# A change to a kernel

A Trainium2 kernel in Tile. Each change is traced through the code before it is run; then its result is given, and at the end why.

## The inputs

From the reference program:

~~~python
D_MODEL = 2048
BATCH = 1
SEQ = 256
DEPTH = 1
MEM_LEN = 256
D_MIX = 2 * D_MODEL
GM_WIDTH = D_MODEL // 2 * 2 // 2 * 2 // 2
GM_WIDTH = D_MIX // 2
GM_GROUPS = 4
GM_CHUNK = 128
SSM_WIDTH = D_MIX - GM_WIDTH
SSM_HEADDIM = 64
SSM_HEADS = SSM_WIDTH // SSM_HEADDIM
SSM_GROUPS = 8
SSM_STATE = 128
SSM_CONV = 4
SSM_CHUNK = 128
SSM_CONV_CH = SSM_WIDTH + 2 * SSM_GROUPS * SSM_STATE
IN_COLS = 2 * GM_WIDTH + SSM_WIDTH + SSM_CONV_CH + SSM_HEADS
XA_HEADS = 4
XA_HEADDIM = D_MODEL // XA_HEADS
D_FF = 5632
EPS = 1e-6
kernel_name = "hybrid_gmlp_ssd_macaron_memxattn"
_drawn_inputs = setup_inputs
def setup_inputs(seed: int = 0) -> dict:
    key = jax.random.key(seed)
    ks = jax.random.split(key, 32)
    f32 = jnp.float32
    def nrm(k, shape, scale):
        return jax.random.normal(k, shape, f32) * scale
    def gain(k, shape):
        return 1.0 + 0.1 * jax.random.normal(k, shape, f32)
    L = DEPTH
    dt0 = jnp.exp(jax.random.uniform(ks[12], (L, SSM_HEADS), f32) * (np.log(0.1) - np.log(0.001)) + np.log(0.001))
    dt_bias = dt0 + jnp.log(-jnp.expm1(-dt0))
    return {
        "x": nrm(ks[0], (BATCH, SEQ, D_MODEL), 1.0),
        "mem": nrm(ks[1], (BATCH, MEM_LEN, D_MODEL), 1.0),
        "ffn1_norm": gain(ks[2], (L, D_MODEL)),
        "ffn1_w_gu": nrm(ks[3], (L, D_MODEL, 2 * D_FF), D_MODEL ** -0.5),
        "ffn1_w_down": nrm(ks[4], (L, D_FF, D_MODEL), D_FF ** -0.5),
        "mix_norm": gain(ks[5], (L, D_MODEL)),
        "w_in": nrm(ks[6], (L, D_MODEL, IN_COLS), D_MODEL ** -0.5),
        "gm_v_norm": gain(ks[7], (L, GM_WIDTH)),
        "gm_w_s": nrm(ks[8], (L, GM_GROUPS, GM_CHUNK, GM_CHUNK), GM_CHUNK ** -0.5),
        "gm_b_s": gain(ks[9], (L, GM_GROUPS, GM_CHUNK)),
        "ssm_conv_w": nrm(ks[10], (L, SSM_CONV, SSM_CONV_CH), SSM_CONV ** -0.5),
        "ssm_conv_b": nrm(ks[11], (L, SSM_CONV_CH), 0.02),
        "ssm_dt_bias": dt_bias,
        "ssm_a_log": jnp.log(jax.random.uniform(ks[13], (L, SSM_HEADS), f32, 1.0, 16.0)),
        "ssm_d": gain(ks[14], (L, SSM_HEADS)),
        "ssm_norm": gain(ks[15], (L, SSM_WIDTH)),
        "w_out": nrm(ks[16], (L, D_MIX, D_MODEL), D_MIX ** -0.5),
        "xa_norm": gain(ks[17], (L, D_MODEL)),
        "mem_norm": gain(ks[18], (L, D_MODEL)),
        "xa_w_q": nrm(ks[19], (L, D_MODEL, D_MODEL), D_MODEL ** -0.5),
        "xa_w_kv": nrm(ks[20], (L, D_MODEL, 2 * D_MODEL), D_MODEL ** -0.5),
        "xa_w_o": nrm(ks[21], (L, D_MODEL, D_MODEL), D_MODEL ** -0.5),
        "ffn2_norm": gain(ks[22], (L, D_MODEL)),
        "ffn2_w_gu": nrm(ks[23], (L, D_MODEL, 2 * D_FF), D_MODEL ** -0.5),
        "ffn2_w_down": nrm(ks[24], (L, D_FF, D_MODEL), D_FF ** -0.5),
        "final_norm": gain(ks[25], (D_MODEL,)),
    }
def setup_inputs(seed=0):
    import zlib
    import numpy as np
    out = dict(_drawn_inputs(seed))
    spreads = {}
    factors = {'ssm_conv_b': 3.972, 'xa_norm': 7.312, 'mem_norm': 5.096, 'ffn2_norm': 6.719}
    for name, (base, spread) in spreads.items():
        noise = np.random.default_rng([zlib.crc32(name.encode()), seed]).standard_normal(out[name].shape)
        drawn = base * np.exp(spread * noise) if base else spread * noise
        out[name] = __import__('jax').numpy.asarray(drawn.astype(out[name].dtype))
    for name, factor in factors.items():
        out[name] = (out[name] * factor).astype(out[name].dtype)
    return out
~~~

## The kernel

This version passes the check below. Parts that the changes do not touch are left out, as marked.

~~~python
from contextlib import ExitStack
import concourse.bass as bass
import concourse.tile as tile
from concourse import mybir
from concourse.masks import make_identity
from concourse._compat import with_exitstack
F32 = mybir.dt.float32
F32R = mybir.dt.float32r
U16 = mybir.dt.uint16
AF = mybir.ActivationFunctionType
ALU = mybir.AluOpType
AX = mybir.AxisListType
PSUM = bass.MemoryType.PSUM
DRAM = bass.MemoryType.DRAM
P = 128
D = 2048
S = 256
NT = S // P
DFF = 5632
GM = 2048
SSM = 2048
HEADS = 32
HD = 64
GROUPS = 8
REP = HEADS // GROUPS
CONV = 4
XH = 4
XD = D // XH
EPS = 1e-6
BIG = 3.0e38
NC = 512
KG = 4
KP = 2
LOG1P_TERMS = 9
C_FFN1, C_MIX, C_SSM, C_XA, C_MEM, C_FFN2 = (16 * i for i in range(6))
C_CW = 96
C_CB = C_CW + 128
C_GB = C_CB + 32
N_COLS = C_GB + 4
@with_exitstack
def hybrid_layer(ctx: ExitStack, tc: tile.TileContext, x, xt, mem, memt, w_gu1, w_dn1, w_in, w_s, w_out,
                 w_q, w_kv, w_o, w_gu2, w_dn2, cols, rows, gm_vn, fin, out):
    nc = tc.nc
    const = ctx.enter_context(tc.tile_pool(name="const", bufs=1))
    wraw = ctx.enter_context(tc.tile_pool(name="wraw", bufs=3))
    whigh = ctx.enter_context(tc.tile_pool(name="whigh", bufs=3))
    wlow = ctx.enter_context(tc.tile_pool(name="wlow", bufs=2))
    wsum = ctx.enter_context(tc.tile_pool(name="wsum", bufs=1))
    wshigh = ctx.enter_context(tc.tile_pool(name="wshigh", bufs=1))
    wslow = ctx.enter_context(tc.tile_pool(name="wslow", bufs=1))
    big = ctx.enter_context(tc.tile_pool(name="big", bufs=12))
    tmp = ctx.enter_context(tc.tile_pool(name="tmp", bufs=6))
    small = ctx.enter_context(tc.tile_pool(name="small", bufs=2))
    mm = ctx.enter_context(tc.tile_pool(name="mm", bufs=8, space=PSUM))
    dram = ctx.enter_context(tc.tile_pool(name="dram", bufs=1, space=DRAM))
    steps, put_off = [0], []
    def pe(ins):
        return tc.keep_in_program_order(ins)
    def matmul(out, lhsT, rhs, start=False, stop=False):
        return pe(nc.tensor.matmul(out, lhsT=lhsT, rhs=rhs, start=start, stop=stop))
    def transpose(out, in_, identity):
        return pe(nc.tensor.transpose(out=out, in_=in_, identity=identity))
    def later(fn, by=1, bankless=False):
        put_off.append((steps[0] + by, len(put_off), fn, bankless))
    def step(shut=False, of=1):
        steps[0] += of
        for job in sorted(put_off, key=lambda j: j[:2]):
            if job[0] <= steps[0] and (job[3] or not shut):
                put_off.remove(job)
                job[2]()
    def slot(shape, dtype, name):
        return big.tile(shape, dtype, name=name, tag="slot")
    def half_k(dtype, name):
        return tmp.tile([P, NC], dtype, name=name, tag="t2k")
    def side(name):
        return mm.tile([P, NC], F32, name=name, tag="bank")
    h = [const.tile([P, NT, NC], F32, name=f"h{n}") for n in range(4)]
    x_v = x.rearrange("(t p) d -> p t d", p=P)
    def x_load(i, queue=nc.sync):
        c = i * KP * P
        queue.dma_start(out=h[c // NC][:, :, c % NC:c % NC + KP * P], in_=x_v[:, :, c:c + KP * P])
    def turned_load(w, i, queue, to=None):
        to = half_k(F32, "turned").rearrange("p (k s) -> p k s", k=KP) if to is None else to
        queue.dma_start(out=to, in_=w[i * KP * P:(i + 1) * KP * P, :].rearrange("(k p) s -> p k s", p=P))
        return to
    x_turned = {0: turned_load(xt, 0, nc.scalar)}
    col = const.tile([P, N_COLS], F32, name="col")
    nc.sync.dma_start(out=col[:, :C_MIX], in_=cols[:, :C_MIX])
    x_turned[2] = turned_load(xt, 2, nc.scalar)
    warm = const.tile([P, 1], F32, name="warm")
    nc.vector.memset(warm, 0.0)
    nc.scalar.activation(warm, warm, AF.Silu)
    rowb = const.tile([P, 3, HEADS], F32, name="rowb")
    ident = const.tile([P, P], F32, name="ident")
    make_identity(nc, ident)
    ones = const.tile([P, P], F32, name="ones")
    nc.gpsimd.memset(ones, 1.0)
    neghalf = const.tile([P, NT], F32, name="neghalf")
    nc.gpsimd.memset(neghalf, -0.5)
    pair = const.tile([2 * HEADS, HEADS], F32, name="pair")
    nc.gpsimd.tensor_tensor(out=pair, in0=ident[:2 * HEADS, :HEADS], in1=ident[:2 * HEADS, HEADS:2 * HEADS], op=ALU.add)
    PLAIN = {(0, 0): 0, (0, 1): 1, (1, 0): 2, (1, 1): 3}
    FOR_SUMS = {(0, 0): 0, (1, 0): 1, (1, 1): 2, (0, 1): 3}
    def behind(instructions):
        order = ExitStack()
        for ins in instructions:
            order.enter_context(tc.issue_after(ins))
        return order
    last_load = []
    def from_dram(lined=True, **kw):
        with behind(last_load if lined and planned else ()):
            ins = nc.sync.dma_start(**kw).ins
        if lined:
            last_load[:] = [ins]
    def load(w, r0, cs, at, fine=False):
        raw = wraw.tile([P, 2 * KP, NC], F32, name="raw")
        rows = w[r0:r0 + KP * P, :]
        if at is PLAIN and cs[1] == cs[0] + NC:
            from_dram(out=raw.rearrange("p (k j) n -> p k j n", j=2), in_=rows[:, cs[0]:cs[0] + 2 * NC].rearrange(
                "(k p) (j n) -> p k j n", p=P, j=2))
# ... lines 121 to 135 left out
    def plan(w, r0, cs, kinds, order=None):
        for i in order or range(len(kinds)):
            planned.append((w, r0 + i * KP * P, cs, FOR_SUMS if kinds[i] == "S" else PLAIN))
    def weights(w, r0, cs, at):
        key = id(w), r0, cs
        raw = ready.pop(key) if key in ready else load(w, r0, cs, at)
        if planned and planned[0][0] is w and planned[0][1:3] == (r0, cs):
            planned.pop(0)
            for item in planned[:2]:
                if (id(item[0]), *item[1:3]) not in ready:
                    ready[id(item[0]), item[1], item[2]] = load(*item)
        return raw
    last_cast = []
    def high(pool, x, n):
        t = pool.tile([P, 2 * KP, NC], F32R, name="hi")
        with behind(last_cast):
            last_cast[:] = [nc.scalar.copy(out=t[:, :n], in_=x[:, :n]).ins]
        return t
    last_split = []
    def split_op(**kw):
        with behind(last_split):
            last_split[:] = [nc.vector.tensor_tensor(**kw).ins]
    def low(pool, x, hi, n):
        t = pool.tile([P, 2 * KP, NC], F32R, name="lo")
        split_op(out=t[:, :n], in0=x[:, :n], in1=hi[:, :n].bitcast(F32), op=ALU.subtract)
        return t
    def split(raw, fine=False):
        if not fine:
            hi = high(whigh, raw, 2 * KP)
            return hi, low(wlow, raw, hi, 2 * KP)
        hi = whigh.tile([P, 2 * KP, NC], F32R, name="hi")
        lo = wlow.tile([P, 2 * KP, NC], F32R, name="lo")
        for b in range(2 * KP):
            nc.scalar.copy(out=hi[:, b], in_=raw[:, b])
            split_op(out=lo[:, b], in0=raw[:, b], in1=hi[:, b].bitcast(F32), op=ALU.subtract)
        return hi, lo
    def split_sums(raw):
        t = wsum.tile([P, 4, NC], F32, name="sum")
        split_op(out=t[:, 0:2], in0=raw[:, 0:3:2], in1=raw[:, 3:4].broadcast_to([P, 2, NC]), op=ALU.add)
        split_op(out=t[:, 2], in0=t[:, 0], in1=raw[:, 2], op=ALU.add)
        split_op(out=t[:, 3], in0=t[:, 2], in1=raw[:, 1], op=ALU.add)
        hi = high(whigh, raw, 3)
        lo = low(wlow, raw, hi, 3)
        thi = high(wshigh, t, 4)
        tlo = low(wslow, t, thi, 4)
        return [(hi[:, i], lo[:, i]) for i in range(3)] + [(thi[:, i], tlo[:, i]) for i in range(4)]
    def proj_tok(w, r0, xts, cs, evac, kts=D // P):
        n = kts // KP
        ps = {}
        for i in range(n):
# ... lines 186 to 189 left out
            for t, k in order:
                if t not in ps:
                    ps[t] = [side("acc") for _ in range(2)]
                kt = i * KP + k
                xt = xts[kt // KG][:, kt % KG, :]
                xh, xl = xt[:, t * P:(t + 1) * P], xt[:, S + t * P:S + (t + 1) * P]
                first, last = kt == 0, kt == n * KP - 1
# ... lines 197 to 204 left out
    SOWN = {"m2": (2, 1), "m3": (7, 2), "m4": (3, 6)}
    SHARED = {"m1": (0, 0), "m6": (6, 5), "m5": (5, 3), "m7": (4, 4)}
    HOME = {(0, 0): "m2", (0, 1): "m3", (1, 0): "m4", (1, 1): "c11"}
    def tokens(x, k, t=None):
        f, n = (0, NT) if t is None else (t, 1)
        if len(x.shape) == 4:
            return tuple(x[:, i, 2 * k + f:2 * k + f + n].rearrange("p f s -> p (f s)") for i in range(2))
        return tuple(x[:, k, i * S + f * P:i * S + (f + n) * P] for i in range(2))
    def proj_sum(w, r0, xps, kinds, cs, mid, evac, order=None, fine=0, by_token=False):
# ... lines 214 to 218 left out
        def product(name, pairs, stop):
            start = name not in banks
            if start:
                banks[name] = side("acc")
            seq = [x for ah, al, bh, bl in pairs for x in ((ah, bh), (ah, bl), (al, bh))]
            for m, (a, b) in enumerate(seq):
                matmul(banks[name], a, b, start=start and m == 0, stop=stop and m == len(seq) - 1)
        def last_two():
            splits = []
# ... lines 228 to 238 left out
        for m, i in enumerate(order):
            end = m == n - 1
            if by_token and m == n - 2:
                assert kinds[i] == kinds[order[-1]] == "C"
                last_two()
# ... lines 244 to 246 left out
            if sums:
# ... lines 248 to 252 left out
                for name in names:
                    f, b = {**SOWN, **SHARED}[name]
                    product(name, [(x[:, 0, f], x[:, 1, f], *parts[b])],
                            m == s_at[-1] if name in SHARED else end)
                    if m == s_at[-1] and name == "m7":
                        mid([banks[k] for k in ("m1", "m6", "m5", "m7")])
            else:
# ... lines 260 to 265 left out
                for a, ((t, j), ks) in enumerate(turns):
                    name = HOME[t, j]
                    product(name, [(*tokens(x, k, t), hi[:, 2 * k + j], lo[:, 2 * k + j]) for k in ks],
                            m == (c_at[-1] if name == "c11" else n - 1))
                    if end and ks[-1] == KP - 1:
                        evac(t, j, banks[name])
                    if a == len(turns) // 2 - 1:
# ... lines 273 to 276 left out
    def proj_feat(w, xts, n0):
        ps = {}
        n = D // P // (2 * KP)
        for i in range(n):
            raw = wraw.tile([P, 2 * KP, NC], F32, name="raw")
# ... lines 282 to 287 left out
            for a in range(0, len(order), 4):
                for w_part in (hi, lo):
                    for k, c in order[a:a + 4]:
                        kt = 2 * i * KP + k
                        if c not in ps:
                            ps[c] = side("acc")
                        xt = xts[kt // KG][:, kt % KG, :]
                        w_kc = w_part[:, k, c * P:(c + 1) * P]
                        if w_part is hi:
# ... lines 297 to 301 left out
    def sum_sq(ss, src):
        junk = half_k(F32, "junk")
        return nc.scalar.activation(junk, src, AF.Square, accum_out=ss)
    def rstd_of(ss, name):
        n = ss.shape[1]
        r = small.tile([P, n], F32, name=f"rstd_{name}", bufs=1)
        ms = small.tile([P, n], F32, name="ms")
        nc.vector.tensor_reduce(out=ms, in_=ss, axis=AX.X, op=ALU.add)
        nc.vector.tensor_scalar(out=ms, in0=ms, scalar1=1.0 / D, scalar2=EPS, op0=ALU.mult, op1=ALU.add)
        nc.gpsimd.tensor_tensor(out=r, in0=ms, in1=neghalf[:, :n], op=ALU.pow)
        return r
    def write_planes(srcs, n=NC):
        planes = dram.tile([len(srcs) * P, 2, n], U16, name="planes", tag="planes", bufs=4)
        for t, src in enumerate(srcs):
            halves = tmp.tile([P, 2 * n], U16, name="halves", tag="t2k")
            nc.scalar.copy(out=halves.rearrange("p (b n) -> p b n", b=2),
                           in_=src.bitcast(U16).rearrange("p (n b) -> p b n", b=2))
            nc.gpsimd.dma_start(out=planes[t * P:(t + 1) * P].rearrange("p b n -> p (b n)"), in_=halves)
        return planes
    def read_turned(to, planes, c0, n, lined=False):
        from_dram(lined, out=to, in_=planes[:, :, c0:c0 + n].rearrange("s b n -> (s b) n"), transpose=True)
    def turn_over(srcs, by, put, lined=False):
        planes = write_planes(srcs)
        def fetch(q):
            to = half_k(F32, "turned")
            read_turned(to.bitcast(U16).rearrange("p (k s) -> p k s", k=KP), planes, q * P, KP * P, lined)
            later(lambda: put(to.rearrange("p (k s) -> p k s", k=KP), q), by=by[1], bankless=True)
        for q in (0, 2):
            later(lambda q=q: fetch(q), by=by[0] + (0 if lined else q / 4), bankless=True)
    def in_turn(src, last, op, c0=None):
        if not src.tensor.name.startswith("turned") or c0 is not None and c0 < C_MIX:
            return op()
        with behind(last):
            ins = op()
        last[:] = [ins.ins]
        return ins
    def to_operand(srcs, dst, q, c0=None, of=None):
        of = q if of is None else of
        if isinstance(srcs, list):
            ps = side("tpose").rearrange("p (k s) -> p k s", k=2)
            for k in range(2):
                for t in range(NT):
                    transpose(out=ps[:, k, t * P:(t + 1) * P],
                              in_=srcs[t][:, (of + k) * P:(of + k + 1) * P], identity=ident)
        else:
            ps = srcs
        if c0 is None:
            hi = in_turn(ps, last_cast, lambda: nc.scalar.copy(out=dst[:, q:q + 2, :S], in_=ps))
# ... lines 350 to 353 left out
            for k in range(2):
                hi = in_turn(ps, last_cast, lambda k=k: nc.scalar.activation(
                    dst[:, q + k, :S], ps[:, k, :], AF.Copy, scale=scs[k]), c0)
            for k in range(2):
                lo = in_turn(ps, last_split, lambda k=k: nc.vector.scalar_tensor_tensor(
                    out=dst[:, q + k, S:], in0=ps[:, k, :], scalar=scs[k], in1=dst[:, q + k, :S].bitcast(F32),
                    op0=ALU.mult, op1=ALU.subtract), c0)
        return hi.ins, lo.ins
    def operand_later(srcs, to, name, c0=None, by=1):
        def half(q):
            if q == 0:
                to.append(slot([P, KG, 2 * S], F32R, name))
            return to_operand(srcs, to[at], q, c0)
        at = len(to) + sum(1 for o in owed if o is to)
        owed.append(to)
        def first():
            owed.remove(to)
            assert len(to) == at
            half(0)
            later(lambda: half(2), by=0)
        later(first, by)
    def operand_turned(srcs, to, name, c0=None, by=(1, 4), lined=False):
        at = len(to) + sum(1 for o in owed if o is to)
        owed.append(to)
        def put(src, q):
            if q == 0:
                owed.remove(to)
                assert len(to) == at
                to.append(slot([P, KG, 2 * S], F32R, name))
            to_operand(src, to[at], q, c0)
        turn_over(srcs, by, put, lined)
    owed = []
    class Pieces(dict):
        def __init__(self, kinds, name, donor=None):
            self.kinds, self.name, self.half, self.made, self.donor = kinds, name, None, {}, donor
            self.due = 0
        def add(self, srcs, q, c0):
            return self.put(len(self), srcs, q, c0)
        def home(self, at):
            kind, donor = self.kinds[at], self.donor
            if self.half is None and donor is not None and len(donor) == len(donor.kinds):
                self.half, donor.half = donor.half, None
            if kind == "S":
                dst = slot([P, 2, 8, P], F32R, self.name + "s")
            elif self.half is None:
                two = slot([P, 2, KP, 2 * S], F32R, self.name)
                dst, self.half = two[:, 0], two[:, 1]
            else:
                dst, self.half = self.half, None
            self[at] = dst
            return dst
        def put(self, at, srcs, q, c0):
            dst = self.home(at)
            if self.kinds[at] == "C":
                self.made[at] = to_operand(srcs, dst, 0, c0, q)
                return
            if isinstance(srcs, list):
                ps = side("tpose").rearrange("p (f s) -> p f s", f=4)
                for f in range(4):
                    k, t = divmod(f, 2)
                    transpose(out=ps[:, f], in_=srcs[t][:, (q + k) * P:(q + k + 1) * P], identity=ident)
            else:
                ps = srcs.rearrange("p k (t s) -> p (k t) s", t=NT)
            self.made[at] = self.sums(dst, ps, None if c0 is None else c0 + q)
        def sums(self, dst, ps, c0=None):
            in_sbuf = ps.tensor.name.startswith("turned")
            if not in_sbuf or c0 is not None:
                a = half_k(F32, "forms").rearrange("p (f s) -> p f s", f=4)
            if in_sbuf and c0 is None:
                a = ps
            elif c0 is None:
                nc.scalar.copy(out=a, in_=ps)
            else:
                for k in range(2):
                    in_turn(ps, last_cast, lambda k=k: nc.scalar.activation(
                        a[:, 2 * k:2 * k + 2], ps[:, 2 * k:2 * k + 2], AF.Copy, scale=col[:, c0 + k:c0 + k + 1]), c0)
            b = half_k(F32, "forms").rearrange("p (f s) -> p f s", f=4)
            in_turn(ps, last_split, lambda: nc.vector.tensor_tensor(
                out=b[:, 0:2], in0=a[:, 1:2].broadcast_to([P, 2, P]), in1=a[:, 0:4:3], op=ALU.subtract), c0)
            nc.vector.tensor_tensor(out=b[:, 2], in0=a[:, 0], in1=b[:, 1], op=ALU.subtract)
            nc.vector.tensor_tensor(out=b[:, 3], in0=a[:, 2], in1=b[:, 2], op=ALU.subtract)
            for x, f0, f1 in ((a, 0, 4), (b, 4, 8)):
                hi = in_turn(x, last_cast, lambda: nc.scalar.copy(out=dst[:, 0, f0:f1], in_=x))
                lo = nc.vector.tensor_tensor(out=dst[:, 1, f0:f1], in0=x, in1=dst[:, 0, f0:f1].bitcast(F32),
                                             op=ALU.subtract)
            return hi.ins, lo.ins
        def turn_later(self, srcs, by, c0=None, at=None, lined=False):
            if at is None:
                at = self.due
                self.due += 2
            turn_over(srcs, by, lambda to, q: self.put(at + q // 2, to, q, c0), lined)
        def later(self, srcs, c0=None, by=1):
            for q in (0, 2):
                later(lambda q=q: self.add(srcs, q, c0), by)
    class Normed:
        def __init__(self, name, c0, kinds=None, bys=None, stats_by=3):
            self.bys, self.stats_by = bys, stats_by
            self.name, self.c0 = name, c0
            self.xts = [] if kinds is None else Pieces(kinds, f"xp_{name}")
            self.ss = small.tile([P, NT, 4], F32, name=f"ss_{name}", bufs=1)
        def chunk(self, n, by=1):
            srcs = [h[n][:, t, :] for t in range(NT)]
            if n < 2 and not isinstance(self.xts, Pieces):
                operand_turned(srcs, self.xts, f"xt_{self.name}{n}", self.c0 + n * KG, (2.5 + 1.5 * n, 2.5))
                self.stats(n)
            elif isinstance(self.xts, Pieces):
                for i in (2 * n, 2 * n + 1):
                    later(lambda i=i: self.xts.put(i, srcs, i % 2 * KP, self.c0 + n * KG),
                          self.bys.get(i, by))
                later(lambda: self.stats(n), self.stats_by)
            else:
                operand_later(srcs, self.xts, f"xt_{self.name}{n}", self.c0 + n * KG, by)
                self.stats(n)
        def stats(self, n):
            for t in range(NT):
                sum_sq(self.ss[:, t, n:n + 1], h[n][:, t, :])
            if n == 3:
                self.rstd = rstd_of(self.ss, self.name)
    def axpy(y, a, x):
        return nc.vector.scalar_tensor_tensor(out=y, in0=x, scalar=a, in1=y, op0=ALU.mult, op1=ALU.add)
    def parts_of(banks):
        m1, m6, m5, m7 = banks
        a, z, y, y2 = (half_k(F32, "part") for _ in range(4))
        nc.scalar.copy(out=a, in_=m1)
        total(z, m6, a, ALU.subtract)
        total(y, m5, z)
        total(z, m7, z)
        total(y2, m7, y)
        return a, y, z, y2
    def add_sum(w, r0, xps, kinds, order, scale, done=None, each=None, by_token=False):
        for n in (0, 2):
            def mid(banks):
                m1, m6, m5, m7 = banks
                a, v, y = (half_k(F32, "part") for _ in range(3))
                nc.scalar.copy(out=a, in_=m1)
                total(v, m6, a, ALU.subtract)
                axpy(h[n][:, 0, :], scale, a)
                total(y, m5, v)
                total(v, m7, v)
                axpy(h[n + 1][:, 0, :], scale, y)
                total(y, m7, y)
                axpy(h[n][:, 1, :], -scale, v)
                axpy(h[n + 1][:, 1, :], scale, y)
            def evac(t, j, ps):
                ins = axpy(h[n + j][:, t, :], scale, ps)
                if each is not None:
                    each(n + j, t, ins)
            proj_sum(w, r0, xps, kinds[n // 2], (n * NC, (n + 1) * NC), mid, evac, order,
                     by_token=by_token and n == 2)
            if done is not None:
                done(n)
                done(n + 1)
    def total(out, a, b, op=ALU.add):
        nc.vector.tensor_tensor(out=out, in0=a, in1=b, op=op)
    GU_KINDS, GU_ORDER = "CSCSCSCC", [0, 2, 1, 4, 3, 6, 5, 7]
    FIRST_KINDS, FIRST = "CCCCCSCC", [0, 2, 4, 6, 1, 3, 5, 7]
    DN_KINDS = {5: ("CCSCSCSCCC", None), 6: ("CCCCSCCSCCSS", [0, 1, 4, 2, 7, 3, 5, 10, 6, 11, 8, 9])}
    def ffn(nrm, w_gu, w_dn, done=None, each=None, fine=0, by_token=False):
        for c_from, c_to in ((0, 5), (5, 11)):
            kinds, turn = DN_KINDS[c_to - c_from]
            hts = Pieces(kinds, "hid", nrm.xts)
            for c in range(c_from, c_to):
                m = {}
                gs = []
                def mid(banks):
                    m["m1"], m["y"], m["z"], m["y2"] = parts_of(banks)
                def evac(t, j, ps):
                    g, u = (m["z"], m["y2"]) if t else (m["m1"], m["y"])
                    if j == 0:
                        total(g, ps, g, ALU.subtract if t else ALU.add)
                        nc.scalar.activation(g, g, AF.Silu, scale=nrm.rstd[:, t:t + 1])
                        return
                    total(u, ps, u)
                    nc.vector.scalar_tensor_tensor(out=g, in0=u, scalar=nrm.rstd[:, t:t + 1], in1=g,
                                                   op0=ALU.mult, op1=ALU.mult)
                    gs.append(g)
                if c == 0:
                    proj_sum(w_gu, 0, nrm.xts, FIRST_KINDS, (c * NC, DFF + c * NC), mid, evac, FIRST, fine)
                else:
                    proj_sum(w_gu, 0, nrm.xts, GU_KINDS, (c * NC, DFF + c * NC), mid, evac, GU_ORDER)
                hts.turn_later(gs, (1, 4))
            last = c_to == 11
            add_sum(w_dn, c_from * NC, hts, (kinds, kinds), turn, 0.5, done if last else None, each if last else None,
                    last and by_token)
    BYS = {4: 1, 6: 1.5, 5: 2.5, 7: 3}
    n1 = Normed("ffn1", C_FFN1, GU_KINDS)
    def first_load(i, fine=False):
        ready[id(w_gu1), i * KP * P, (0, DFF)] = load(w_gu1, i * KP * P, (0, DFF), PLAIN, fine)
    first_load(0, True)
    first_load(2, True)
    x_turned[4] = turned_load(xt, 4, nc.sync)
    first_load(4, True)
    def x_operand(i, then=None):
        n1.xts.put(i, x_turned.pop(i), i % 2 * KP, n1.c0 + i // 2 * KG)
        if then is not None:
            x_turned[then] = turned_load(xt, then, nc.sync)
    def h_fetch(n):
        with behind(last_split):
            nc.vector.memset(h[n][:, :, 0:NC:KP * P], 0.0)
        for i in (2 * n, 2 * n + 1):
            x_load(i, nc.gpsimd)
    idle = const.tile([P, S], F32, name="idle")
    nc.vector.memset(idle, 0.0)
    def keep_busy(n):
        ps = side("idle")
        for i in range(n):
            matmul(ps[:, :S], idle[:, :P], idle, start=True, stop=True)
    keep_busy(5)
    x_operand(0)
    for i, then, by in ((2, 6, 0.5), (4, 1, 1), (6, 3, 2), (1, 5, 3), (3, 7, 4), (5, None, 5), (7, None, 6)):
        later(lambda i=i, then=then: x_operand(i, then), by=by)
    for n in range(4):
        later(lambda n=n: h_fetch(n), by=2.5 + n)
    for n in range(4):
        later(lambda n=n: n1.stats(n), by=5.5 + n / 2)
    def late_loads():
        with behind(n1.xts.made[7]):
            nc.vector.memset(col[:, C_MIX:], 0.0)
            nc.vector.memset(rowb, 0.0)
        nc.gpsimd.dma_start(out=col[:, C_MIX:], in_=cols[:, C_MIX:])
        nc.gpsimd.dma_start(out=rowb, in_=rows.rearrange("(o r) h -> o r h", o=1).broadcast_to([P, 3, HEADS]))
    later(late_loads, by=12)
    nx = Normed("mix", C_MIX)
    ffn(n1, w_gu1, w_dn1, nx.chunk, fine=3)
    misc = wsum.tile([P, 4, NC], F32, name="sum").rearrange("p a n -> p (a n)")
# ... lines 579 to 581 left out
    misc2 = wshigh.tile([P, 4, NC], F32, name="hi").rearrange("p a n -> p (a n)")
# ... lines 583 to 590 left out
    def spread_rstd():
        rb_ps = side("rb")
        for t in range(NT):
            diag = half_k(F32, "diag")
            nc.vector.tensor_scalar(out=diag[:, :P], in0=ident, scalar1=rstd[:, t:t + 1], scalar2=None, op0=ALU.mult)
            matmul(rb_ps[:, t * P:(t + 1) * P], ones, diag[:, :P], start=True, stop=True)
        nc.scalar.copy(out=rstd_b, in_=rb_ps[:, :S])
    later(spread_rstd, by=3)
    PAD = CONV - 1
# ... lines 600 to 603 left out
    def gather(ps):
        xis = []
        for q in range(2):
            low_terms = half_k(F32, "lows").rearrange("p (c s) -> p c s", c=2)
            for i in range(2):
                xi = xin[turn[0] % len(xin)]
                turn[0] += 1
                nc.scalar.copy(out=low_terms[:, i], in_=ps[2 * q + i][:, S:])
                nc.vector.tensor_tensor(out=xi[:, PAD:], in0=ps[2 * q + i][:, :S], in1=low_terms[:, i], op=ALU.add)
                xis.append(xi)
        return xis
    def conv_silu(xi, ct, out_):
        nc.vector.tensor_tensor(out=xi[:, PAD:], in0=xi[:, PAD:], in1=rstd_b, op=ALU.mult)
        acc = half_k(F32, "cacc")[:, :S]
        for k in range(CONV):
            wk = col[:, C_CW + k * 32 + ct:C_CW + k * 32 + ct + 1]
            if k == 0:
                nc.scalar.activation(acc, xi[:, :S], AF.Copy, scale=wk)
            else:
                nc.vector.scalar_tensor_tensor(out=acc, in0=xi[:, k:k + S], scalar=wk, in1=acc,
                                               op0=ALU.mult, op1=ALU.add)
        nc.scalar.activation(out_, acc, AF.Silu, bias=col[:, C_CB + ct:C_CB + ct + 1])
    raw_dt = wraw.tile([P, KG, NC], F32, name="raw")
    raw_dt = raw_dt[:, 0, :].rearrange("p (k h) -> p k h", h=HEADS)
    nc.sync.dma_start(out=raw_dt, in_=w_in[:, DT0:DT0 + HEADS].rearrange("(k p) h -> p k h", p=P))
    def raw_dts():
        wd = whigh.tile([P, 2 * KP, NC], F32R, name="hi").rearrange("p a n -> p (a n)")[:, :2 * NC]
        wd = wd.rearrange("p (k h) -> p k h", h=2 * HEADS)
        nc.scalar.copy(out=wd[:, :, :HEADS], in_=raw_dt)
        nc.vector.tensor_tensor(out=wd[:, :, HEADS:], in0=raw_dt, in1=wd[:, :, :HEADS].bitcast(F32), op=ALU.subtract)
        pdt = side("dt")
        for k in range(D // P):
            matmul(pdt[:2 * HEADS, :], wd[:, k, :], nx.xts[k // KG][:, k % KG, :],
                   start=(k == 0), stop=(k == D // P - 1))
        dtf = half_k(F32, "dtf")
        nc.scalar.copy(out=dtf[:2 * HEADS, :], in_=pdt[:2 * HEADS, :])
        later(lambda: make_dt(dtf))
    def make_dt(dtf):
# ... lines 642 to 649 left out
        sp = [small.tile([P, NT, HEADS], F32, name=f"sp{i}", bufs=1) for i in range(3)]
        ex = small.tile([P, NT + 1, HEADS], F32, name="ex", bufs=1)
# ... lines 652 to 672 left out
    dt = small.tile([P, NT, HEADS], F32, name="dt", bufs=1)
    cum = small.tile([P, NT, HEADS], F32, name="cum", bufs=1)
    ecum = small.tile([P, HEADS], F32, name="ecum", bufs=1)
    cum_rows = dram.tile([NT, HEADS * P], F32, name="cum_rows")
    def make_cum(dta):
        cts = []
        for t in range(NT):
            cps = side("cps")
            matmul(cps[:HEADS, :P], dta[:, t, :], upper, start=True, stop=True)
            ct = half_k(F32, "cumt")
            nc.scalar.copy(out=ct[:HEADS, :P], in_=cps[:HEADS, :P])
            nc.gpsimd.dma_start(out=cum_rows[t].rearrange("(h l) -> h l", h=HEADS), in_=ct[:HEADS, :P])
            cts.append(ct)
        later(lambda: cum_tokens(cts))
    def cum_tokens(cts):
        for t in range(NT):
            cps = side("cps")
            transpose(out=cps[:, :HEADS], in_=cts[t][:HEADS, :P], identity=ident[:HEADS, :HEADS])
            nc.vector.tensor_copy(out=cum[:, t, :], in_=cps[:, :HEADS])
        nc.scalar.activation(ecum, cum[:, 1, :], AF.Exp)
    y = [slot([P, HEADS, HD], F32, f"y{t}") for t in range(NT)]
    def x_tokens(c, i0, xf):
        planes = write_planes([xf[:, i, :] for i in range(2)], S)
        def fetch(t):
            h0 = (c * 4 + i0) * 2
            read_turned(y[t][:, h0:h0 + 4, :].bitcast(U16).rearrange("p h d -> p (h d)"), planes, t * P, P)
        for t in range(NT):
            later(lambda t=t: fetch(t), by=1, bankless=True)
    for c in range(4):
        xis = gather(proj_feat(w_in, nx.xts, X0 + c * NC))
        if c == 0:
            later(raw_dts)
# ... lines 705 to 711 left out
    def b_tokens(q):
        planes = dram.tile([P, 2, NC], U16, name="planes", tag="planes", bufs=4)
        halves = tmp.tile([P, 2 * NC], U16, name="halves", tag="t2k")
        halves_v = halves.rearrange("p (b g n) -> p b g n", b=2, g=4)
        for g in range(4):
            nc.scalar.copy(out=halves_v[:, :, g, :],
                           in_=bt[:, q * 4 + g, :P].bitcast(U16).rearrange("p (n b) -> p b n", b=2))
        nc.gpsimd.dma_start(out=planes.rearrange("p b n -> p (b n)"), in_=halves)
        later(lambda: read_turned(btok[:, q * 4:q * 4 + 4, :].bitcast(U16), planes, 0, NC), by=1, bankless=True)
    for c in range(4):
        xis = gather(proj_feat(w_in, nx.xts, B0 + c * NC))
        dst = bt if c < 2 else ctr
        for i in range(4):
# ... lines 725 to 727 left out
    def per_head(ap, n):
        return ap.unsqueeze(2).broadcast_to([P, ap.shape[1], n])
    dend = small.tile([P, HEADS], F32, name="dend", bufs=1)
    scan = {}
    def scan_start(t, j):
        if j == 0:
            scan["xdt"] = scan[f"xdt{t}"] = xdt = slot([P, HEADS, HD], F32, "xdt")
            nc.vector.tensor_tensor(out=xdt, in0=y[t], in1=per_head(dt[:, t, :], HD), op=ALU.mult)
            nc.vector.tensor_tensor(out=y[t], in0=y[t], in1=per_head(rowb[:, 2, :], HD), op=ALU.mult)
        dec = slot([P, 16, P], F32, "dec")
        nc.gpsimd.dma_start(
            out=dec.rearrange("p h l -> p (h l)"),
            in_=cum_rows[t:t + 1, j * 16 * P:(j + 1) * 16 * P].broadcast_to([P, 16 * P]))
        later(lambda: scan_decay(t, j, dec), by=1.5)
    def scan_decay(t, j, dec):
# ... lines 743 to 749 left out
        for i in range(4):
            matmul(sc[:, i, :], bt[:, j * 4 + i, t * P:(t + 1) * P], ctr[:, j * 4 + i, t * P:(t + 1) * P],
                   start=True, stop=True)
        dec4 = dec.rearrange("p (g r) l -> p g r l", r=REP)
        nc.vector.tensor_tensor(out=dec4, in0=dec4, in1=sc.unsqueeze(2).broadcast_to([P, 4, REP, P]),
                                op=ALU.mult)
        scan["dec"] = dec
    def scan_apply(t, j):
        dec, xdt = scan["dec"], scan["xdt"]
        for q in range(2):
            yp = side("yp").rearrange("p (h d) -> p h d", d=HD)
            for i in range(8):
                hh = q * 8 + i
                matmul(yp[:, i, :], dec[:, hh, :], xdt[:, j * 16 + hh, :], start=True, stop=True)
            ys = y[t][:, j * 16 + q * 8:j * 16 + q * 8 + 8, :]
            nc.vector.tensor_tensor(out=ys, in0=yp, in1=ys, op=ALU.add)
        if j == 0:
            return
        if t == 0:
            nc.scalar.activation(dend, dend, AF.Exp)
            nc.vector.tensor_tensor(out=xdt, in0=xdt, in1=per_head(dend, HD), op=ALU.mult)
            later(scan_states, by=2)
        else:
            for q in range(4):
                yo = side("yo")
                for i in range(2):
                    g = q * 2 + i
                    matmul(yo[:, i * S:(i + 1) * S], ctr[:, g, P:], scan["states"][:, g, :], start=True, stop=True)
                tq = half_k(F32, "yoff").rearrange("p (h d) -> p h d", d=HD)
                nc.vector.tensor_tensor(out=tq, in0=yo.rearrange("p (h d) -> p h d", d=HD),
                                        in1=per_head(ecum[:, q * 8:q * 8 + 8], HD), op=ALU.mult)
                ys = y[t][:, q * 8:q * 8 + 8, :]
                nc.vector.tensor_tensor(out=ys, in0=ys, in1=tq, op=ALU.add)
    def scan_states():
        scan["states"] = states = wslow.tile([P, GROUPS, REP * HD], F32, name="lo")
        xdt = scan["xdt0"]
        for q in range(4):
            st = side("st").rearrange("p (g d) -> p g d", g=2)
            for i in range(2):
                g = q * 2 + i
                matmul(st[:, i, :], btok[:, g, :], xdt[:, g * REP:(g + 1) * REP, :], start=True, stop=True)
            nc.any.tensor_copy(out=states[:, q * 2:q * 2 + 2, :], in_=st)
    nc.gpsimd.dma_start(out=wst, in_=w_s.rearrange("g s t -> s g t"))
    nc.gpsimd.affine_select(out=wst, in_=wst, pattern=[[0, 4], [1, P]], compare_op=ALU.is_ge, fill=0.0,
                            base=0, channel_multiplier=-1)
    v = [slot([P, 4, NC], F32, f"v{t}") for t in range(NT)]
    ss_v = small.tile([P, NT, 4], F32, name="ss_v", bufs=1)
    for i, (by, to) in enumerate(((3, 8), (8, 12), (14, 18.5), (18.5, 23))):
        later(lambda i=i: scan_start(i // 2, i % 2), by=by)
        later(lambda i=i: scan_apply(i // 2, i % 2), by=to)
    OUT_KINDS = "CCCCSCSC", "SCSCSCSC"
    OUT_TURNS = "CCCCCCSC" + OUT_KINDS[1], OUT_KINDS[0] + OUT_KINDS[1]
    XA_KINDS, MEM_KINDS, O_KINDS = "CCCCCSCS", "CCCCCCSS", "CCCSCSCC"
    XA_ORDER, MEM_ORDER = [0, 1, 2, 5, 3, 7, 4, 6], [0, 1, 2, 6, 3, 7, 4, 5]
    for c0 in (V0, U0, Z0):
        for c in (c0, c0 + 2 * NC):
            plan(w_in, 0, (c, c + NC), "C" * 8)
    for n in (0, 2):
        plan(w_out, 0, (n * NC, (n + 1) * NC), OUT_TURNS[n // 2])
    for w, c0, kinds, order in ((w_q, 0, XA_KINDS, XA_ORDER), (w_kv, 0, MEM_KINDS, MEM_ORDER), (w_kv, D, MEM_KINDS, MEM_ORDER)):
        for hd in (0, 2):
            plan(w, 0, (c0 + hd * XD, c0 + (hd + 1) * XD), kinds, order)
    for n in (0, 2):
        plan(w_o, 0, (n * NC, (n + 1) * NC), O_KINDS)
    for c in (0, 2):
        def evac(t, ps):
            for j in range(2):
                nc.scalar.activation(v[t][:, c + j, :], ps[j], AF.Gelu_apprx_tanh, scale=rstd[:, t:t + 1])
                sum_sq(ss_v[:, t, c + j:c + j + 1], v[t][:, c + j, :])
        proj_tok(w_in, 0, nx.xts, (V0 + c * NC, V0 + (c + 1) * NC), evac)
    wss = []
    def mixed_weights():
        rstd_v = rstd_of(ss_v, "v")
        for t in range(NT):
            w1 = half_k(F32, "wss").rearrange("p (g t) -> p g t", g=4)
            nc.vector.tensor_scalar(out=w1, in0=wst, scalar1=rstd_v[:, t:t + 1], scalar2=None, op0=ALU.mult)
            wss.append(w1)
    def make_mixed(g):
        wn = half_k(F32, "wn")
        nc.gpsimd.dma_start(out=wn, in_=gm_vn[:, g * NC:(g + 1) * NC].broadcast_to([P, NC]))
        for t in range(NT):
            mx = side("mixed")
            matmul(mx, wss[t][:, g, :], v[t][:, g, :], start=True, stop=True)
            nc.vector.tensor_tensor(out=v[t][:, g, :], in0=mx, in1=wn, op=ALU.mult)
    mixed_weights()
    for g in range(4):
        later(lambda g=g: make_mixed(g), by=2 + g)
    ats = Pieces(OUT_KINDS[0], "at")
    for c in (0, 2):
        gss = [[], []]
        def evac(t, ps):
            for j in range(2):
                g = half_k(F32, "gate")
                nc.scalar.activation(g, ps[j], AF.Gelu_apprx_tanh, scale=rstd[:, t:t + 1])
                nc.vector.scalar_tensor_tensor(out=g, in0=v[t][:, c + j, :],
                                               scalar=col[:, C_GB + c + j:C_GB + c + j + 1],
                                               in1=g, op0=ALU.add, op1=ALU.mult)
                gss[j].append(g)
        proj_tok(w_in, 0, nx.xts, (U0 + c * NC, U0 + (c + 1) * NC), evac)
        for j in range(2):
            ats.turn_later(gss[j], (5 + j, 1 + (j == 0)), lined=True)
    ss_m = small.tile([P, NT, 4], F32, name="ss_m", bufs=1)
    for c in (0, 2):
        def evac(t, ps):
            for j in range(2):
                g = half_k(F32, "gate")
                nc.scalar.activation(g, ps[j], AF.Silu, scale=rstd[:, t:t + 1])
                ys = y[t][:, (c + j) * 8:(c + j + 1) * 8, :].rearrange("p h d -> p (h d)")
                nc.vector.tensor_tensor(out=ys, in0=ys, in1=g, op=ALU.mult)
                sum_sq(ss_m[:, t, c + j:c + j + 1], ys)
        proj_tok(w_in, 0, nx.xts, (Z0 + c * NC, Z0 + (c + 1) * NC), evac)
    rstd_m = rstd_of(ss_m, "m")
    mts = Pieces(OUT_KINDS[1], "mt")
    def m_operand(c):
        gs = []
        for t in range(NT):
            ys = y[t][:, c * 8:c * 8 + 8, :].rearrange("p h d -> p (h d)")
            nc.vector.tensor_scalar(out=ys, in0=ys, scalar1=rstd_m[:, t:t + 1], scalar2=None, op0=ALU.mult)
            gs.append(ys)
        mts.later(gs, C_SSM + c * KG)
    for c in range(4):
        later(lambda c=c: m_operand(c), by=1 + c)
    na = Normed("xa", C_XA, XA_KINDS, {4: 1, 6: 1, 5: 1.5, 7: 2}, 8)
    class Both:
        made = {}
        def __getitem__(self, i):
            return ats[i] if i < 8 else mts[i - 8]
    add_sum(w_out, 0, Both(), OUT_TURNS, None, 1.0, na.chunk)
    def split_to(dst, src):
        nc.scalar.copy(out=dst[:, :, :S], in_=src)
        nc.vector.tensor_tensor(out=dst[:, :, S:], in0=src, in1=dst[:, :, :S].bitcast(F32), op=ALU.subtract)
    def prep_mem():
        ss_mem = small.tile([P, NT, 4], F32, name="ss_mem", bufs=1)
        for t in range(NT):
            m_t = slot([P, 4, NC], F32, f"mem{t}")
            nc.gpsimd.dma_start(out=m_t.rearrange("p c n -> p (c n)"), in_=mem[t * P:(t + 1) * P, :])
            for c in range(4):
                nc.scalar.activation(m_t[:, c, :], m_t[:, c, :], AF.Square, accum_out=ss_mem[:, t, c:c + 1])
        turned = []
        for half in range(2):
            two = slot([P, 4, KP, S], F32, "memturned")
            for i in range(4):
                turned_load(memt, half * 4 + i, nc.gpsimd, two[:, i])
                turned.append(two[:, i])
        return turned, rstd_of(ss_mem, "mem")
    def heads(w, xps, kinds, order, c, take):
        parts = {}
        def mid(banks):
            parts.update(enumerate(parts_of(banks)))
        def evac(t, j, ps):
            x = parts[2 * t + j]
            total(x, ps, x, ALU.subtract if (t, j) == (1, 0) else ALU.add)
            take(j, t, x)
        proj_sum(w, 0, xps, kinds, (c, c + XD), mid, evac, order)
    qts, kts, mem_ts = [], [], Pieces(MEM_KINDS, "memt")
    def by_head(to, name, scale=None):
        got = {}
        def take(j, t, x):
            got[j, t] = x
            if scale is not None:
                nc.scalar.mul(x, x, scale[:, t:t + 1])
            if t == 1:
                operand_later([got[j, 0], got[j, 1]], to, name, by=1 + j / 2)
        return take
    for hd in (0, 2):
        heads(w_q, na.xts, XA_KINDS, XA_ORDER, hd * XD, by_head(qts, "qt"))
        if hd == 0:
            mem_turned, rstd_mem = prep_mem()
        for at, by in (((0, 2), (1, 2), (2, 6), (3, 6.5), (4, 7), (5, 7.5)), ((6, 1), (7, 2)))[hd // 2]:
            later(lambda at=at: mem_ts.put(at, mem_turned[at], at % 2 * KP, C_MEM + at // 2 * KG), by=by)
    lscale = small.tile([P, NT], F32, name="lscale", bufs=1)
    nc.gpsimd.tensor_scalar(out=lscale, in0=na.rstd, scalar1=float(XD) ** -0.5, scalar2=None, op0=ALU.mult)
    pts = []
    def attend(hd, kt):
        lg = side("logits").rearrange("p (t m) -> p t m", t=NT)
        for t in range(NT):
            for i in range(4):
                qh, ql = qts[hd][:, i, t * P:(t + 1) * P], qts[hd][:, i, S + t * P:S + (t + 1) * P]
                matmul(lg[:, t, :], qh, kt[:, i, :S], start=(i == 0), stop=False)
                matmul(lg[:, t, :], qh, kt[:, i, S:])
                matmul(lg[:, t, :], ql, kt[:, i, :S], start=False, stop=(i == 3))
        mx = small.tile([P, NT], F32, name="mx")
        nc.vector.tensor_reduce(out=mx, in_=lg, axis=AX.X, op=ALU.max)
        nc.vector.scalar_tensor_tensor(out=mx, in0=mx, scalar=-1.0, in1=lscale, op0=ALU.mult, op1=ALU.mult)
        pr = half_k(F32, "probs").rearrange("p (t m) -> p t m", t=NT)
        sm = small.tile([P, NT], F32, name="sm")
        for t in range(NT):
            nc.scalar.activation(pr[:, t, :], lg[:, t, :], AF.Exp, bias=mx[:, t:t + 1], scale=lscale[:, t:t + 1],
                                 accum_out=sm[:, t:t + 1])
        nc.vector.reciprocal(out=sm, in_=sm)
        for t in range(NT):
            nc.vector.tensor_scalar(out=pr[:, t, :], in0=pr[:, t, :], scalar1=sm[:, t:t + 1], scalar2=None, op0=ALU.mult)
        later(lambda: turn_probs(hd, pr), by=1.5)
    def turn_probs(hd, pr):
        tps = side("tpose").rearrange("p (m s) -> p m s", m=2)
        for m in range(2):
            for t in range(NT):
                transpose(out=tps[:, m, t * P:(t + 1) * P], in_=pr[:, t, m * P:(m + 1) * P], identity=ident)
        if hd % 2 == 0:
            pts.append(slot([P, 2, 2, 2 * S], F32R, "pts"))
        split_to(pts[hd // 2][:, hd % 2], tps)
    for hd in (0, 2):
        heads(w_kv, mem_ts, MEM_KINDS, MEM_ORDER, hd * XD, by_head(kts, "kt", rstd_mem))
        for j in range(2):
            later(lambda hd=hd + j: attend(hd, kts[hd]), by=2 + j / 2)
    ots = Pieces(O_KINDS, "ot")
    def weigh(hd, vv, q):
        op = side("o").rearrange("p (k s) -> p k s", k=2)
        for k in range(2):
            fs = slice((q * 2 + k) * P, (q * 2 + k + 1) * P)
            for m in range(NT):
                pt = pts[hd // 2][:, hd % 2, m, :]
                matmul(op[:, k, :], vv[:, m, 0, fs], pt[:, :S], start=(m == 0), stop=False)
                matmul(op[:, k, :], vv[:, m, 0, fs], pt[:, S:])
                matmul(op[:, k, :], vv[:, m, 1, fs], pt[:, :S], start=False, stop=(m == NT - 1))
        at = len(ots)
        dst = ots.home(at)
        if O_KINDS[at] == "C":
            split_to(dst, op)
        else:
            ots.sums(dst, op.rearrange("p k (t s) -> p (k t) s", t=NT))
    for hd in (0, 2):
        vvs = [slot([P, 2, 2, XD], F32R, "vv") for _ in range(2)]
        def take(j, m, x):
            nc.scalar.mul(vvs[j][:, m, 0, :], x, rstd_mem[:, m:m + 1])
            nc.vector.scalar_tensor_tensor(out=vvs[j][:, m, 1, :], in0=x, scalar=rstd_mem[:, m:m + 1],
                                           in1=vvs[j][:, m, 0, :].bitcast(F32), op0=ALU.mult, op1=ALU.subtract)
# ... lines 977 to 982 left out
    ss_f = small.tile([P, NT, 4], F32, name="ss_f", bufs=1)
    o_v = out.rearrange("(t p) d -> p t d", p=P)
    fws, pre = {}, {}
    def finish(n, t, added):
# ... lines 987 to 992 left out
        if n == 2:
            pre[t] = small.tile([P, 1], F32, name=f"pre{t}", bufs=1)
# ... lines 995 to 998 left out
        r = small.tile([P, 1], F32, name=f"rstd_f{t}", bufs=1)
        ms = small.tile([P, 1], F32, name="ms")
        nc.vector.tensor_scalar(out=ms, in0=ss_f[:, t, 3:4], scalar1=1.0 / D, scalar2=pre[t], op0=ALU.mult, op1=ALU.add)
        nc.gpsimd.tensor_tensor(out=r, in0=ms, in1=neghalf[:, :1], op=ALU.pow)
        for m in (2, 0, 3, 1):
            o = h[m][:, t, :]
            if m < 2:
                nc.scalar.mul(o, o, r)
            elif m == 2:
                nc.vector.tensor_scalar(out=o, in0=o, scalar1=r, scalar2=None, op0=ALU.mult)
            else:
                nc.vector.scalar_tensor_tensor(out=o, in0=o, scalar=r, in1=fws[m], op0=ALU.mult, op1=ALU.mult)
            queue = nc.sync if m > 1 else nc.scalar if t else nc.gpsimd
            queue.dma_start(out=o_v[:, t, m * NC:(m + 1) * NC], in_=o)
    ffn(n2, w_gu2, w_dn2, each=finish, by_token=True)
    assert not put_off
def kernel(**inputs):
# ... lines 1016 to 1019 left out
    def per_partition(v):
        return np.ascontiguousarray(v.reshape(-1, P).T)
# ... lines 1022 to 1033 left out
    args = {k: nc.dram_tensor(f"in_{k}", v.shape, mybir.dt.from_np(v.dtype), kind="ExternalInput").ap()
            for k, v in arrays.items()}
    out = nc.dram_tensor("out_0", (S, D), F32, kind="ExternalOutput").ap()
# ... lines 1037 to 1041 left out
~~~

## The check

Each version is built for the chip and then run in the instruction-level simulator with its race detector on. The run must end, and the outputs must be finite and agree with the reference within bounds. A version can fail by a data race, a semaphore race, a deadlock, NaN or inf, wrong values, a read of memory that it has not written, or a refusal by the build. The simulator fills memory that was never written with NaN and refuses most reads of bytes that still belong to an earlier tile. Tile gives a tile its slot at its first write; tiles of one tag take their slots in the order in which the code first writes them, while other ready work may be reordered; a deadlock over slots is found when the kernel is built.

## Change 1, to the kernel above

~~~diff
--- before.py
+++ after.py
@@ -456,6 +456,9 @@
             if n < 2 and not isinstance(self.xts, Pieces):
                 operand_turned(srcs, self.xts, f"xt_{self.name}{n}", self.c0 + n * KG, (2.5 + 1.5 * n, 2.5))
                 self.stats(n)
+            elif n < 2 and self.name == "xa":
+                self.xts.turn_later(srcs, (5 + 1.5 * n, 1.5), self.c0 + n * KG, 2 * n, lined=True)
+                later(lambda: self.stats(n), self.stats_by)
             elif isinstance(self.xts, Pieces):
                 for i in (2 * n, 2 * n + 1):
                     later(lambda i=i: self.xts.put(i, srcs, i % 2 * KP, self.c0 + n * KG),
@@ -866,9 +869,9 @@
             ys = y[t][:, c * 8:c * 8 + 8, :].rearrange("p h d -> p (h d)")
             nc.vector.tensor_scalar(out=ys, in0=ys, scalar1=rstd_m[:, t:t + 1], scalar2=None, op0=ALU.mult)
             gs.append(ys)
-        mts.later(gs, C_SSM + c * KG)
+        mts.turn_later(gs, (4 + c * 0.75, 1.5), C_SSM + c * KG, 2 * c, lined=True)
     for c in range(4):
-        later(lambda c=c: m_operand(c), by=1 + c)
+        later(lambda c=c: m_operand(c), by=1 + c / 4, bankless=True)
     na = Normed("xa", C_XA, XA_KINDS, {4: 1, 6: 1, 5: 1.5, 7: 2}, 8)
     class Both:
         made = {}
~~~

### Trace

1. The diff, hunk by hunk.
 - `Normed.chunk`: for name "xa" and n 0 or 1, `xts.put` from `h[n]` (PE transposes, PSUM bank "bank") becomes `turn_later(srcs, (5 + 1.5*n, 1.5), c0, 2*n, lined=True)`. It touches DRAM tag "planes" (4), tmp tag "t2k" (6), and the sync queue. `stats` keeps delay 8.
 - `m_operand`: `mts.later` becomes `mts.turn_later(..., (4 + 0.75*c, 1.5), ..., 2*c, lined=True)`.
 - The `m_operand` jobs move from 1 + c to 1 + c/4 and become bankless.

2. Are the piece indices and scales the same? Old: `put(i, srcs, i%2*KP, c0+n*KG)`. New: `self.put(at + q // 2, to, q, c0)` with at = 2n and q = 0, 2. For n=1 that gives pieces 2 and 3 with q 0 and 2, which are the same pairs. For mts, c=3 gives pieces 6 and 7 with `C_SSM + 12`. `put` passes q as `of` for kind C and uses `c0 + q` for kind S, as before. `to_operand` is partly left out, but `x_operand` hands it turned tiles with the same q values.

3. Who writes the source bytes? `m_operand` scales `ys` on VectorE, then `write_planes` reads it on ScalarE into `halves`; GpSimd's queue stores planes [256, 2, 512] U16. For xa, `done(0)` and `done(1)` follow `proj_sum`, so every `axpy` into h[0] and h[1] is already written in program order. Tile tracks these tiles, DRAM included. Each turned tile is 256 features by 256 tokens of fp32, 2 KiB, matching `(k s)` with k=2.

4. Operand legality: the transposing DMA goes from DRAM to SBUF on sync with a 2-byte dtype and partition counts that are multiples of 16. The Trainium skill's DMA page asks for HWDGE and warns that two transposing streams corrupt each other; every transpose here is issued on sync.

5. Are the pieces present before they are read? `proj_sum` is partly left out. FIRST uses piece 7 at m=7 with delay 6 and piece 2 at m=1 with delay 0.5, which fits one unit per piece. On half units, mts c=0: prepared 1, fetched 5, put 6.5, used from m=8. c=1: 1.5, 6.5, 8, used at 10. c=2: 1.5, 7, 8.5, used at 12. c=3: 2, 8.5, 10, used at 14. For xa: fetched 5 and 6.5, put 6.5 and 8, inside the second 16-piece pass and before w_q. All come in time.

6. When are the planes written and fetched? The four mts chunks write four `planes` tiles. The ats planes were fetched within 6 units and Z lasts about 16. The two xa planes are first written after pass one, past the last mts fetch at about 9.

7. Does t2k overfill? Turned tiles live from fetch to put, and an S piece adds two "forms". At 6.5 the fetch of c=1 (due 6.25) sorts before the put of c=0: 4 turned + 2 forms = 6. At 8: c=1 and c=2 turned, plus 2 forms = 6. At 8.5: fetch of c=3 first, c=2 and c=3 turned, plus 2 forms = 6. That is exactly the limit, with nothing over.

8. What if steps were coarser around the S pieces? With whole units c=1 would be put at 9, after c=3's fetch (due 8.25). Then 6 turned tiles would be live when `a` needs a slot: a cycle. The step calls lie in left-out lines of `proj_sum`; delays such as 0.5, 1.5 and 2.5 and the mid-piece place `a == len(turns) // 2 - 1` suggest half units, at least for C pieces. This stays a residual risk. `mid` takes its three tiles at m=14, after the puts.

9. xa in t2k: 4 turned at 6.5, and pieces 0 to 3 are all C, so no forms; `junk` adds one when `stats` runs. That fits.

10. "slot" (12): y is now free after `write_planes`, earlier than before. ats holds 5 and mts 6 = 11. xa's two slots come at 6.5 and 8 of pass two, when ats pieces 0 to 3 are consumed. Pressure falls.

11. Order edges: `in_turn` with c0 ≥ C_MIX orders the casts and splits that read a turned tile behind the previous one in program order, and `from_dram` puts fetches behind the last load. Both edges point backwards. The sync queue may wait for a turned slot, but its release needs only earlier loads while the live count is at most 6.

12. Weighing: data, indices and scales match. The riskiest new access is the t2k allocation of `forms` in `sums` beside four turned tiles, closed by the count of 6 on half steps. If it fails, a slot deadlock at build is first. The forecast is a pass.

Verdict before the run: it passes the check (chance of passing: 75 in 100).

### Result

The version deadlocked.

~~~text
DeadlockException: Deadlock detected!
Tile forms_9258 (needed by I-9259, InstActivation from kernel.py::428) is waiting for a slot of tag 't2k' of pool 'tmp' (bufs=6); all of that tag's slots are held by turned_9161, turned_9163, turned_9182, turned_9184, turned_9253, turned_9255.
Tile raw_9320 (needed by I-9321, InstDMACopy from kernel.py::112) is waiting for a slot of tag 'raw' (without tag= or offset=, a tile's tag is its name) of pool 'wraw' (bufs=3); all of that tag's slots are held by raw_9186, raw_9216, raw_9290.
If the tiles on a line above must be live at the same time, raise bufs= for their tag or give some of them another tag.
  line 1040, in kernel: with tile.TileContext(nc) as tc:
~~~

## Trying a fix

Step 8 named this risk. Six `turned` tiles, 9161 to 9255, fill the six slots of `t2k` when an S piece's `forms_9258` needs one. That matches whole-unit stepping around S pieces, though its steps are left out. `raw_9320` likely waits behind it. `m_operand` must fetch c=3 after c=1's put.

~~~diff
--- before.py
+++ after.py
@@ -870,5 +870,5 @@
             nc.vector.tensor_scalar(out=ys, in0=ys, scalar1=rstd_m[:, t:t + 1], scalar2=None, op0=ALU.mult)
             gs.append(ys)
-        mts.turn_later(gs, (4 + c * 0.75, 1.5), C_SSM + c * KG, 2 * c, lined=True)
+        mts.turn_later(gs, (4 + c, 1.5), C_SSM + c * KG, 2 * c, lined=True)
     for c in range(4):
         later(lambda c=c: m_operand(c), by=1 + c / 4, bankless=True)
~~~

If an S piece steps a whole unit, c=1 is put at 9 from due 8.5, and c=3's fetch becomes due at 9, after it. Four turned tiles and two forms then make six at most, also at 7. c=3 is put at 11, before its use at 14. The xa fetches hold four turned tiles and need no forms. The main risk is a left-out step or another user of `t2k`; a pass is likely. Chance of passing: 82 in 100.

The patched version passed the check.

The pass confirms that the new fetch delays remove the slot cycle on `t2k`; it does not show the step size, which the try inferred from left-out lines, and the patched version was not run on a chip. The patch cures the fault for the check. It keeps the turning through DRAM and gives up part of the fetches' lead: c=1, 2 and 3 are due 0.25, 0.5 and 0.75 later. No other printed place needs mending.

## Why change 1 failed

The rule that decides the case is the message's: a tile waits while all slots of its tag are held. It meets the sort in `step`, which runs due jobs by due time, so a fetch due at 8.25 goes before a put due at 8.5 when one step covers both. Before the change `mts.later` turned through PSUM, so an S piece took only its two `forms` from `t2k` and no turned tile waited there.

On a chip. The build stops while the instructions are being ordered, so no program exists and nothing reaches a chip.

The trace in hindsight. Step 8 worked out the cycle and then set it aside because delays such as 0.5 and 1.5 "suggest half units, at least for C pieces". A delay does not fix the step size, since `job[0] <= steps[0]` only rounds it up, and the pieces at risk are S pieces. `of=1` is the printed default, and step 5 itself counted one unit per piece.

Step 7's live counts and step 5's put times rest on half units throughout. If the steps that end S pieces are whole, the put times 6.5, 8.5 and 10 become 7, 9 and 11, and c=1, due at 8.5, is put at 9. The xa put times of 6.5 and 8 in steps 5 and 10 rest on the same count, and so does the 6.5 of step 9. Step 11 called the edges harmless "while the live count is at most 6", but six turned tiles alone leave no slot for `forms`. Step 12's claim that the count was closed therefore falls. The runs do not contradict steps 2, 3 and 4 on indices, scales and legality.

To carry over. When staged work moves into a shared slot tag through delayed jobs, round every due time up to the step grid, sort the jobs within each step, and count live tiles at each put including the scratch it allocates. If the count closes only on a finer grid than the default step, treat the slot cycle as open.
